# A change to a kernel

A Trainium2 kernel in Tile. Each change is traced through the code before it is run; then its result is given, and at the end why.

## The inputs

From the reference program:

~~~python
D_MODEL = 1024
BATCH = 1
SEQ = 512
DEPTH = 1
DILATED_GROUPS = ((128, 1), (512, 4), (2048, 16))
N_ATT_GROUPS = 3
ATT_HEADS_PER_GROUP = 4
ATT_HEAD_DIM = 128
ATT_WIDTH = N_ATT_GROUPS * ATT_HEADS_PER_GROUP * ATT_HEAD_DIM
ATT_OUT_WIDTH = ATT_HEADS_PER_GROUP * ATT_HEAD_DIM
ATT_Q_BLOCK = 128
ROPE_THETA = 500000.0
ROPE_DIMS = ATT_HEAD_DIM // 4
MLSTM_HEADS = 4
MLSTM_WIDTH = D_MODEL
MLSTM_HEAD_DIM = MLSTM_WIDTH // MLSTM_HEADS
MLSTM_CHUNK = 64
CONV_WIDTH = 4
D_FF = ((8 * D_MODEL // 3 + 127) // 128) * 128
RMS_EPS = 1e-6
COL_SIZES = (ATT_WIDTH, ATT_WIDTH, ATT_WIDTH, 2 * MLSTM_WIDTH, MLSTM_WIDTH, MLSTM_WIDTH,
             MLSTM_HEADS, MLSTM_HEADS, D_MODEL, D_MODEL)
IN_WIDTH = 3 * ATT_WIDTH + 4 * MLSTM_WIDTH + 2 * MLSTM_HEADS + 2 * D_MODEL
DEPTH_2 = 2
N_MIXERS = 2
N_HEADS = 16
HEAD_DIM = 64
N_KV_HEADS = 4
GROUP = N_HEADS // N_KV_HEADS
IDX_HEADS = 8
IDX_DIM = 64
TOPK_MAX = 256
Q_BLOCK = 128
ROPE_THETA_2 = 10000.0
CONV_WIDTH_2 = 3
def setup_inputs(seed=0):
    out = dict(first_inputs(seed))
    for name, value in second_inputs(seed + 1).items():
        if name != "x":
            out[name + "_2"] = value
    return out
def setup_inputs(seed=0):
    import zlib
    import numpy as np
    out = dict(_drawn_inputs(seed))
    spreads = {}
    factors = {'conv_b': 8.0,
     'mlstm_i_bias': 64.0,
     'ffn2_post_g': 3.201,
     'norm1_g_2': 6.359,
     'norm2_g_2': 8.0,
     'attn_q_norm_g_2': 8.0,
     'attn_k_norm_g_2': 8.0,
     'idx_k_ln_g_2': 8.0,
     'idx_k_ln_b_2': 8.0}
    for name, (base, spread) in spreads.items():
        noise = np.random.default_rng([zlib.crc32(name.encode()), seed]).standard_normal(out[name].shape)
        drawn = base * np.exp(spread * noise) if base else spread * noise
        out[name] = __import__('jax').numpy.asarray(drawn.astype(out[name].dtype))
    for name, factor in factors.items():
        out[name] = (out[name] * factor).astype(out[name].dtype)
    return out
~~~

## The kernel

This version passes the check below. Parts that the changes do not touch are left out, as marked.

~~~python
import math
from contextlib import ExitStack
import numpy as np
import concourse.bass as bass
import concourse.tile as tile
from concourse import mybir
from concourse._compat import with_exitstack
F32 = mybir.dt.float32
F32R = mybir.dt.float32r
BF = mybir.dt.bfloat16
I32 = mybir.dt.int32
AF = mybir.ActivationFunctionType
ALU = mybir.AluOpType
AX = mybir.AxisListType
P = 128
S = 512
D = 1024
ND = D // P
NT = S // P
DFF = 2816
EPS = 1e-6
NEG = -1e30
STAGES = ("ffn1", "mix", "ffn2", "dsa", "ffn3", "conv", "ffn4")
MIX_COLS = {}
# ... lines 25 to 29 left out
DSA_COLS = {"q": 0, "k": 1024, "v": 1280, "qi": 1536, "ki": 2048, "wi": 2112}
C_ID, C_INV, C_PERM, C_ZSEL, C_EXP, C_MASK, C_ROPC, C_ROPS, C_END = (
    0, 128, 130, 258, 458, 714, 1866, 2378, 2890)
C_KEEP = C_PERM
# ... lines 34 to 60 left out
class Weights:
    NRAW, NHL = 3, 4
    def __init__(self, nc, raw_pool, hl_pool, aside_pools, plan):
        self.nc, self.rp, self.hp, self.ap = nc, raw_pool, hl_pool, aside_pools
        self.units = []
        self.chunks = []
        for key, chunks, subs in plan:
            for i, sub, aside in subs:
                self.units.append((key, len(self.chunks) + i, sub, aside))
            self.chunks += chunks
        self.raw = {}
        self.parts = {}
        self.n_load = self.n_split = self.n_take = self.n_done = self.n_ring = 0
        self.pool_lo = False
    def load(self, n):
        for _ in range(n):
            self._load()
    def _load(self):
        src, kt, cols = self.chunks[self.n_load]
        t = self.rp.tile([P, kt, cols], F32, tag="raw", name=f"raw{self.n_load}")
        self.nc.sync.dma_start(t, src)
        self.raw[self.n_load] = t
        self.n_load += 1
    def _loads(self):
        whole = self.units[max(self.n_split - 1, 0)][1]
        while self.n_load < min(len(self.chunks), whole + self.NRAW):
            self._load()
    def pump(self, most=None):
        nc = self.nc
        todo = len(self.units) if most is None else most
        while self.n_split < min(len(self.units), self.n_done + 2 * self.NHL) and todo:
# ... lines 92 to 99 left out
            hi, lo = (p.tile(shape, F32R, tag=t, name=f"{t}{self.n_split}") for p, t in pools)
# ... lines 101 to 107 left out
    def take(self, key):
        if self.n_split <= self.n_take:
            self.pump()
        assert self.units[self.n_take][0] == key, (self.units[self.n_take][0], key)
        got = self.parts.pop(self.n_take)
        self.n_take += 1
        return got
    def done(self):
        self.n_ring -= not self.units[self.n_done][3]
        self.n_done += 1
        self.pump()
def chunk(w, k0, kt, c0, cols):
    return w[k0 * P:(k0 + kt) * P, c0:c0 + cols].rearrange("(k p) c -> p k c", p=P), kt, cols
def chunk_T(key, w, k0, kt, c0, cols):
    return key, [chunk(w, k0, kt, c0, cols)], [(0, (0, kt, c, min(c + P, cols)), False) for c in range(0, cols, P)]
def chunk_N(key, w, k0, kt, c0, cols):
    return key, [chunk(w, k0, kt, c0, cols)], [(0, (k, k + 2, 0, cols), False) for k in range(0, kt, 2)]
HALVES = ((0, 12), (12, 10))
def plan_out(key, w):
    plan = [chunk_T(key, w, 0, ND, c, 256) for c in range(0, D - 256, 256)]
    subs = [(0, (0, ND, 0, P), False)] + [(0, (k, k + ND // 2, P, 2 * P), True) for k in (0, ND // 2)]
    return plan + [(key, [chunk(w, 0, ND, D - 256, 256)], subs)]
def plan_ffn(n, wg, wu, wd, aside=True, first=False):
    plan = []
    for t0, nt in HALVES:
# ... lines 133 to 145 left out
def plan_mix(A):
    w = A["w_in"][0]
    C = MIX_COLS
# ... lines 149 to 155 left out
    def qk(n):
        return [chunk_T("mix", w, 0, ND, C["qk"] + o + 256 * n, 256) for o in (0, 1024)]
# ... lines 158 to 170 left out
def plan_dsa(A):
    w = A["attn_w_in_2"][0]
    C = DSA_COLS
    plan = [chunk_T("dsa", w, 0, ND, C["ki"], 72)]
    plan += [chunk_T("dsa", w, 0, ND, C["qi"] + 256 * c, 256) for c in range(2)]
    plan.append(chunk_T("dsa", w, 0, ND, C["k"], 256))
    plan += [chunk_T("dsa", w, 0, ND, C["q"] + 256 * c, 256) for c in range(4)]
    plan.append(chunk_T("dsa", w, 0, ND, C["v"], 256))
    return plan + plan_out("dsa", A["attn_w_out_2"][0])
def plan_conv(A):
    w = A["conv_w_in_2"][0]
    plan = []
    for d in range(0, ND, 2):
        for n in (1, 2, 0):
            plan.append(chunk_T("conv", w, 0, ND, D * n + P * d, 256))
    return plan + plan_out("conv", A["conv_w_out_2"][0])
@with_exitstack
def body(ctx: ExitStack, tc: tile.TileContext, A: dict, consts: bass.AP, out: bass.AP,
# ... lines 189 to 192 left out
    cp = ctx.enter_context(tc.tile_pool(name="cst", bufs=1))
    bp = ctx.enter_context(tc.tile_pool(name="big", bufs=1))
    rawp = ctx.enter_context(tc.tile_pool(name="raw", bufs=Weights.NRAW))
    hlp = ctx.enter_context(tc.tile_pool(name="hl", bufs=Weights.NHL))
    tp = ctx.enter_context(tc.tile_pool(name="tmp", bufs=4))
    sp = ctx.enter_context(tc.tile_pool(name="side", bufs=2))
    sp1 = ctx.enter_context(tc.tile_pool(name="side1", bufs=2))
    cl = ctx.enter_context(tc.tile_pool(name="col", bufs=8))
    pmm = ctx.enter_context(tc.tile_pool(name="pmm", bufs=4, space=bass.MemoryType.PSUM))
    pbg = ctx.enter_context(tc.tile_pool(name="pbg", bufs=1, space=bass.MemoryType.PSUM))
    uniq = [0]
    def nm(s):
        uniq[0] += 1
        return f"{s}_{uniq[0]}"
    def big(tag, dt=F32, shape=(P, S)):
        return bp.tile(list(shape), dt, tag=tag, name=nm(tag))
    def tmp(shape=(P, S), dt=F32):
        return tp.tile(list(shape), dt, tag="t", name=nm("t"))
    def side(tag, shape, dt=F32):
        return sp.tile(list(shape), dt, tag=tag, name=nm(tag))
    def colt(shape=(P, 4)):
        return cl.tile(list(shape), F32, tag="col", name=nm("col"))
    def pm():
        return pmm.tile([P, S], F32, tag="mm", name=nm("mm"))
    def pb(tag):
        return pbg.tile([P, 1024], F32, tag=tag, name=nm(tag))
    plan = []
    for st in stages:
        if st == "ffn1":
            plan += plan_ffn(st, A["ffn1_w_gate"][0], A["ffn1_w_up"][0], A["ffn1_w_down"][0], first=True)
        elif st == "ffn2":
            plan += plan_ffn(st, A["ffn2_w_gate"][0], A["ffn2_w_up"][0], A["ffn2_w_down"][0])
# ... lines 225 to 233 left out
    W = Weights(nc, rawp, hlp, (((sp, "ada_w"), (sp, "ada_w")), ((sp1, "wide"), (sp1, "wide"))), plan)
    pre = {"ffn1": "ffn1_pre_g", "mix": "mix_pre_g", "ffn2": "ffn2_pre_g"}
    cst = cp.tile([P, C_KEEP], F32, tag="cst", name="cst")
    nc.scalar.dma_start(cst, consts[:, 0:C_KEEP])
    ident = cst[:, C_ID:C_ID + P]
    g_rows = big("F2", F32, (ND, P))
    if stages[0] in pre:
# ... lines 241 to 244 left out
    for d in range(ND):
        xn.append(big(f"U{d}", F32, (P, NT, P)))
        nc.sync.dma_start(xn[d], A["x"][0, :, P * d:P * (d + 1)].rearrange("(j p) c -> p j c", p=P))
        W.load((0, 1, 0, 2)[d] if d < 4 else 0)
    dram = ctx.enter_context(tc.tile_pool(name="dram", bufs=1, space=bass.MemoryType.DRAM))
    inv_col, sgn_col = cst[:, C_INV:C_INV + 1], cst[:, C_INV + 1:C_INV + 2]
    ones = cp.tile([P, P], F32, tag="ones", name="ones")
    nc.vector.memset(ones, 1.0)
    mhalf = cp.tile([P, 4], F32, tag="mhalf", name="mhalf")
    nc.vector.memset(mhalf, -0.5)
    masks = cp.tile([P, 1152], BF, tag="masks", name="masks")
    rowsA, rowsB = big("F0", F32, (P, P)), big("F1", F32, (P, P))
    at = 0
# ... lines 258 to 274 left out
    gb = cp.tile([P, 1], F32, tag="gb", name="gb")
# ... lines 276 to 278 left out
    cA = cp.tile([P, P], F32, tag="cA", name="cA")
    cB = cp.tile([P, 76], F32, tag="cB", name="cB")
    g_cols = cp.tile([P, ND], F32, tag="g_cols", name="g_cols")
    ps = pb("A")
    nc.tensor.transpose(ps[:, 0:ND], g_rows, ident[0:ND, 0:ND])
    nc.vector.tensor_copy(g_cols, ps[:, 0:ND])
    def gcol(n, d, n_cols=1):
        c = colA[n] + d
        return cA[:, c:c + n_cols]
    half_post = {}
    X = [big(f"X{d}") for d in range(ND)]
    table = [None]
    def act(o, i, f, **kw):
        want = "nle" if f in (AF.Exp, AF.Ln) else "silu" if f == AF.Silu else "sig" if f == AF.Sigmoid else "sin" if f == AF.Sin else None
        if want is not None and want != table[0]:
            if want == "nle":
                nc.scalar.preload_act_table_set("natural_log_exp_and_others")
            table[0] = want
        nc.scalar.activation(o, i, f, **kw)
    csilu = cp.tile([P, ND], F32, tag="csilu", name="csilu")
    def parameters():
        for rows, cols in ((rowsA, cA), (rowsB, cB)):
            ps = pb("B")
            nc.tensor.transpose(ps[:, :P], rows, ident)
            nc.vector.tensor_copy(cols, ps[:, :cols.shape[1]])
        for n in ("ffn1_post_g", "ffn2_post_g"):
            half_post[n] = cp.tile([P, ND], F32, tag="h" + n, name="h" + n)
            nc.vector.tensor_scalar(half_post[n], gcol(n, 0, ND), 0.5, None, op0=ALU.mult)
        act(csilu, cB[:, 64:72], AF.Silu)
        nc.gpsimd.dma_start(masks, consts[:, C_MASK:C_MASK + 1152])
        yield
    class Sums:
        def __init__(self, idle=False):
            self.acc = self.r = None
            self.idle = pm() if idle else None
            self.n = [0, 0]
            self.rest = {}
            self.work = {}
        def square(self, t, h=None):
            c = cols_of(h)
            if self.n[h or 0] == 0:
                self.acc = self.acc or side("acc", (P, S))
                sq = self.acc
            else:
                sq = side("sq", (P, S))
            nc.scalar.activation(sq[:, c], t[:, c], AF.Square)
            for i in (0, 1) if h is None else (h,):
                self.n[i] += 1
            return sq
        def add(self, t, final, eng=None, h=None, sq=None):
            c = cols_of(h)
            sq = sq or self.square(t, h)
            if self.idle and h == 0:
                self.to_columns(self.idle, [(j, sq, final) for j in (0, 1)], sq is self.acc)
            elif final:
                self.rest[h] = sq
            elif sq is not self.acc:
                (eng or nc.vector).tensor_tensor(self.acc[:, c], self.acc[:, c], sq[:, c], op=ALU.add)
        def to_columns(self, ps, todo, start=True):
            for i, (j, t, stop) in enumerate(todo):
                nc.tensor.matmul(ps[:, P * j:P * (j + 1)], t[:, P * j:P * (j + 1)], ones, start=start and i == 0,
                                 stop=stop, skip_group_check=True)
        def gather(self, h=None):
            blocks = range(NT) if h is None else range(2 * h, 2 * h + 2)
            rest = {j: self.rest.get(j // 2, self.rest.get(None)) for j in blocks}
            todo = [(j, self.acc, rest[j] is None) for j in blocks]
            todo += [(j, rest[j], True) for j in blocks if rest[j] is not None]
            if self.idle and h == 0:
                ps = self.idle
            else:
                ps = pb("B" if h else "A")
                self.to_columns(ps, todo)
            v, y = colt(), colt()
            c = slice(blocks[0], blocks[-1] + 1)
            nc.vector.tensor_scalar(v[:, c], ps[:, P * blocks[0]:P * blocks[-1] + 1:P], 1.0 / D, EPS,
                                    op0=ALU.mult, op1=ALU.add)
            nc.gpsimd.tensor_tensor(y[:, c], v[:, c], mhalf[:, c], op=ALU.pow)
            self.work[h] = ps, blocks, c, v, y
        def root(self, h=None):
            _, _, c, v, y = self.work[h]
            z = colt()
            self.r = self.r or colt()
            nc.vector.tensor_tensor(z[:, c], y[:, c], y[:, c], op=ALU.mult)
            nc.vector.scalar_tensor_tensor(z[:, c], v[:, c], -0.5, z[:, c], op0=ALU.mult, op1=ALU.mult)
            nc.vector.scalar_tensor_tensor(self.r[:, c], z[:, c], 1.5, y[:, c], op0=ALU.add, op1=ALU.mult)
        def spread(self, h=None):
            ps, blocks = self.work[h][:2]
            if ps is self.idle:
                ps = pb("A")
            for j in blocks:
                nc.tensor.matmul(ps[:, S + P * j:S + P * (j + 1)], self.r[:, j:j + 1].to_broadcast([P, P]),
                                 ident, start=True, stop=True)
            return ps[:, S:2 * S]
    def cols_of(h):
        return slice(0, S) if h is None else slice(256 * h, 256 * h + 256)
    def mm3(ps, whi, wlo, hhi, hlo, start, stop):
        nc.tensor.matmul(ps, whi, hhi, start=start, stop=False)
        nc.tensor.matmul(ps, whi, hlo, start=False, stop=False)
        nc.tensor.matmul(ps, wlo, hhi, start=False, stop=stop)
    side_work = []
    slow_work = []
    deferred = []
    def step():
        todo, deferred[:] = deferred[:], []
        for f in todo:
            f()
        while side_work:
            try:
                next(side_work[0])
                break
            except StopIteration:
                side_work.pop(0)
    def slow_step():
        if slow_work:
            try:
                next(slow_work[0])
            except StopIteration:
                slow_work.pop(0)
    def finish_side():
        while side_work or deferred:
            step()
    midway = []
    def one_T(key, rhs, m=P):
        hi, lo = W.take(key)
        ps = pm()
        n = len(rhs)
        for k in range(n):
            mm3(ps[:m], hi[:, k, :], lo[:, k, :], rhs[k][0], rhs[k][1], k == 0, k == n - 1)
            if k == n // 2 - 1 and midway:
                midway.pop(0)()
        return ps
    def follow(*then):
        for f in then:
            if callable(f):
                f()
    beside = []
    opening = []
    def proj_T(key, n, rhs, evac, group=0, m=P, late=None, got=None, end=None):
        K = len(rhs)
# ... lines 418 to 421 left out
            def products(c, ks, h):
                (hi, lo), ps, t = parts[c], pss[c], cols_of(h)
                for k in ks:
                    mm3(ps[:hi.shape[2], t], hi[:, k, :], lo[:, k, :], rhs[k][0][:, t], rhs[k][1][:, t],
                        k == 0, k == K - 1)
# ... lines 427 to 469 left out
                def products(ps, ks, h):
                    t = cols_of(h)
                    for k in ks:
                        (hi, lo), kk = two[k // (K // 2)], k % (K // 2)
                        mm3(ps[:, t], hi[:, kk, :], lo[:, kk, :], rhs[k][0][:, t], rhs[k][1][:, t], k == 0, k == K - 1)
# ... lines 475 to 499 left out
    def in_halves(sums, make, between=None):
        todo = [lambda: sums.gather(1), lambda: sums.root(1)]
        Rs = big("R")
        def second():
            for _ in half_maker(sums, make, 1, Rs):
                pass
# ... lines 506 to 513 left out
    def half_maker(sums, make, h, Rs):
        R = sums.spread(h)
# ... lines 516 to 528 left out
    def proj_N(key, kt, lhs, evac, mids=()):
        pss = [pm() for _ in range(NT)]
        for k0 in range(0, kt, 2):
            hi, lo = W.take(key)
            order = [(k, j) for k in range(k0, k0 + 2) for j in range(NT)]
            if k0 + 2 == kt:
                order = [(k, j) for j in range(NT) for k in range(k0, k0 + 2)]
            for k, j in order:
                ahi, alo = lhs(k, j)
# ... lines 538 to 544 left out
            if k0 + 2 < kt:
                W.done()
        for j in range(NT):
            evac(j, pss[j])
        W.done()
    def split(hi, lo, src):
        nc.scalar.copy(hi, src)
        nc.vector.tensor_tensor(lo, src, hi.bitcast(F32), op=ALU.subtract)
    def h_tiles():
        return [(big(f"H{d}", F32R), big(f"L{d}", F32R)) for d in range(ND)]
    xs = [Sums()]
    def x_square(d, h=None, idle=False):
        if d == 0 and not h and any(xs[0].n):
            xs[0] = Sums(idle)
        return xs[0].square(X[d], h)
    def x_done(d, h=None, soon=True, sq=None):
        sq = sq or x_square(d, h)
        xs[0].add(X[d], d == ND - 1 and (soon or h == 1), nc.gpsimd if d < 7 or h is not None else nc.vector, h, sq)
    def gain_only(n, first=False):
        H = h_tiles()
        def make(d, h=None):
            hi, lo = H[d]
            g, t = g_cols[:, d:d + 1] if first else gcol(n, d), cols_of(h)
            nc.scalar.activation(hi[:, t], X[d][:, t], AF.Copy, scale=g)
            return lambda: nc.vector.scalar_tensor_tensor(lo[:, t], X[d][:, t], g, hi.bitcast(F32)[:, t],
                                                          op0=ALU.mult, op1=ALU.subtract)
        return H, make
    def to_sbuf(ps, tag):
        t = big(tag)
        nc.scalar.copy(t, ps)
        return t
    left_over = []
    def times_norm(out, a, d, t, R, Rs):
        if d % 2:
            nc.gpsimd.tensor_tensor(out, a, Rs[:, t], op=ALU.mult)
        else:
            nc.vector.tensor_tensor(out, a, R[:, t], op=ALU.mult)
    def normed(gains, shift):
        H = h_tiles()
        def make(d, h, R, Rs):
            t = cols_of(h)
            hi, lo = H[d]
            xr = tmp()[:, t]
            times_norm(xr, X[d][:, t], d, t, R, Rs)
            yield
            nc.vector.tensor_scalar(xr, xr, gains(d), shift(d), op0=ALU.mult, op1=ALU.add)
            nc.scalar.copy(hi[:, t], xr)
            yield
            nc.vector.tensor_tensor(lo[:, t], xr, hi.bitcast(F32)[:, t], op=ALU.subtract)
        in_halves(xs[0], make, left_over)
        return H
    def ffn(key, H, late, down, end, closing=None):
        R = None
        def got(ps):
            nonlocal R
            R = to_sbuf(ps, "R")
# ... lines 601 to 621 left out
            def products(ps, parts, ks, h=None):
                t = cols_of(h)
                for k in ks:
                    (hi, lo), kk = parts[k // kh], k % kh
                    mm3(ps[:, t], hi[:, kk, :], lo[:, kk, :], acts[k][0][:, t], acts[k][1][:, t], k == 0, k == nt - 1)
# ... lines 627 to 659 left out
    def post_norm(F, sums, gains, more=None):
        def make(d, h, R, Rs):
            t = cols_of(h)
            times_norm(F[d][:, t], F[d][:, t], d, t, R, Rs)
            yield
            nc.vector.scalar_tensor_tensor(X[d][:, t], F[d][:, t], gains(d), X[d][:, t], op0=ALU.mult, op1=ALU.add)
            lo = more(d, h) if more else None
            square = x_square(d, h, not more)
            yield
            if lo:
                lo()
            x_done(d, h, not more, square)
# ... lines 672 to 688 left out
        def go_on():
            next(second)
        left_over.extend([go_on] * 4 + [lambda: (next(second), next(second, None))])
    def ffn_block1(n, H, following):
        F = [None] * ND
        sums = Sums()
        def down(half, d, ps, h=None):
            t = cols_of(h)
            if half == 0:
                F[d] = big(f"F{d}")
                nc.scalar.copy(F[d], ps)
            else:
                nc.vector.tensor_tensor(F[d][:, t], F[d][:, t], ps[:, t], op=ALU.add)
                return lambda: sums.add(F[d], d == ND - 1, nc.gpsimd if d < 7 else nc.vector, h)
        def closing():
            while slow_work:
                slow_step()
                yield
            if not following and "dsa" in stages:
                yield from modulation_end()
# ... lines 709 to 713 left out
    arow = cp.tile([P, P], F32, tag="arow", name="arow")
    brow = []
    modc = cp.tile([P, 96], F32, tag="modc", name="modc")
    gsc = cp.tile([P, 4, ND], F32, tag="gsc", name="gsc")
    def modulation(layers=(0, 1)):
        todo = [(layer, cg, k) for layer in layers for cg in range(8) for k in range(ND)]
        loaded = {}
        def load(i):
            if i < len(todo):
                layer, cg, k = todo[i]
                loaded[i] = side("ada_w", (P, 768))
                nc.gpsimd.dma_start(loaded[i], A["ada_w_2"][layer, k * P:(k + 1) * P, 768 * cg:768 * (cg + 1)])
        waiting = []
        def reduce(layer, cg, acc):
            ps = pb("A")
            nc.tensor.matmul(ps[0:1, 0:512], ones[:, 0:1], acc[:, 0:512], start=True, stop=True)
            nc.tensor.matmul(ps[0:1, 512:768], ones[:, 0:1], acc[:, 512:768], start=True, stop=True)
            for h in range(2):
                row = side("sq", (P, S))
                nc.scalar.copy(row[0:1, 0:384], ps[0:1, 384 * h:384 * (h + 1)])
                r0 = 48 * layer + 6 * cg + 3 * h
                nc.scalar.dma_start(arow[r0:r0 + 3, :], row[0:1, 0:384])
        load(0)
        for i, (layer, cg, k) in enumerate(todo):
            load(i + 1)
            w = loaded.pop(i)
            if k == 0:
                acc = sp1.tile([P, 768], F32, tag="wide", name=nm("wide"))
# ... lines 742 to 755 left out
    def modulation_end():
        br = tmp((96, P))
        nc.vector.tensor_tensor(br, arow[0:96], brow[0], op=ALU.add)
        yield
        ps = pm()
        nc.tensor.transpose(ps[:, 0:96], br, ident[0:96, 0:96])
        nc.vector.tensor_copy(modc, ps[:, 0:96])
        for layer in range(2):
            for i, n in enumerate(("norm1_g_2", "norm2_g_2")):
                sc = modc[:, 48 * layer + 24 * i + 8:48 * layer + 24 * i + 16]
                nc.vector.scalar_tensor_tensor(gsc[:, 2 * layer + i, :], sc, 1.0,
                                               gcol(n, ND * layer, ND), op0=ALU.add, op1=ALU.mult)
    def mod(layer, what, d):
        c = 48 * layer + 8 * what + d
        return modc[:, c:c + 1]
    def ada_norm(layer, i):
        return normed(lambda d: gsc[:, 2 * layer + i, d:d + 1], lambda d: mod(layer, 3 * i, d))
    def gated(layer, i):
        def add(d, ps, h=None):
            t = cols_of(h)
            nc.vector.scalar_tensor_tensor(X[d][:, t], ps[:, t], mod(layer, 3 * i + 2, d), X[d][:, t],
                                           op0=ALU.mult, op1=ALU.add)
        return add
    final_stage = stages[-1]
    leaving, ripe = [], []
    def leave():
        if ripe:
            give(*ripe.pop(0))
        ripe.extend(leaving)
        leaving.clear()
    def give(d, h=None):
        ps = pb("B" if h != 1 else "A")
        js = range(NT) if h is None else range(2 * h, 2 * h + 2)
        for j in js:
            nc.tensor.transpose(ps[:, P * j:P * (j + 1)], X[d][:, P * j:P * (j + 1)], ident)
        o = tmp((P, NT, P))[:, js[0]:js[-1] + 1]
        nc.scalar.copy(o, ps[:, P * js[0]:P * (js[-1] + 1)])
        nc.sync.dma_start(out[0, P * js[0]:P * (js[-1] + 1), P * d:P * (d + 1)].rearrange("(j p) c -> p j c", p=P), o)
    def ffn_block2(key, layer, is_last):
        H = ada_norm(layer, 1)
        add = gated(layer, 1)
        def down(half, d, ps, h=None):
            add(d, ps, h)
            if half:
                if is_last:
                    leaving.append((d, h))
                else:
                    return lambda: x_done(d, h)
# ... lines 804 to 806 left out
    def conv_block(layer):
        H = ada_norm(layer, 0)
        add = gated(layer, 0)
        Z = [(big(f"U{2 * i}", F32R), big(f"U{2 * i + 1}", F32R)) for i in range(ND)]
# ... lines 811 to 824 left out
                nc.vector.scalar_tensor_tensor(y[:, 1:], t[:, :S - 1], w[1], y[:, 1:], op0=ALU.mult, op1=ALU.add)
                nc.vector.scalar_tensor_tensor(y[:, 2:], t[:, :S - 2], w[0], y[:, 2:], op0=ALU.mult, op1=ALU.add)
                hold[i] = y
            else:
                y = hold.pop(i)
                nc.vector.tensor_tensor(y, y, ps, op=ALU.mult)
                split(*Z[d], y)
        proj_T("conv", 24, H, evac, group=4)
        def evac_out(d, ps, h=None):
            add(d, ps, h)
            return lambda: x_done(d, h)
        proj_T("conv", ND, Z, evac_out, end=lambda: xs[0])
    def rstd_wide(out, v, t, scale, bias):
        act(t, v, AF.Ln, scale=scale, bias=bias)
        act(out, t, AF.Exp, scale=-0.5)
    def mixer(H, following):
        xsum = xs[0]
        keep = dram.tile([ND, P, S], F32, name="keep_x")
        ropc, rops = big("rc"), big("rs")
        nc.scalar.dma_start(ropc[0:32, :], consts[0:32, C_ROPC:C_ROPC + S])
        nc.scalar.dma_start(rops[0:32, :], consts[0:32, C_ROPS:C_ROPS + S])
        acol = cp.tile([P, NT, 4], F32, tag="acol", name="acol")
        gates_out = {}
        def gate_rows():
            z = gates[32:36]
            t1, t2 = side("sq", (P, S)), side("sq", (P, S))
            e, u = t1[32:36], t2[32:36]
            t3 = side("acc", (P, S))
            l = t3[32:36]
            nc.scalar.activation(u, z, AF.Abs)
            act(e, u, AF.Exp, scale=-1.0)
            nc.vector.tensor_scalar(u, e, 1.0, None, op0=ALU.add)
            act(l, u, AF.Ln)
            nc.vector.scalar_tensor_tensor(e, u, 1.0, e, op0=ALU.subtract, op1=ALU.subtract)
            yield
            nc.vector.reciprocal(u, u)
            nc.vector.tensor_tensor(e, e, u, op=ALU.mult)
            nc.vector.tensor_tensor(l, l, e, op=ALU.subtract)
            lf = t2[0:4]
            nc.vector.scalar_tensor_tensor(u, z, 0.0, l, op0=ALU.min, op1=ALU.subtract)
            nc.vector.tensor_copy(lf, u)
            yield
            one = t3[0:4]
            nc.vector.memset(one, 1.0)
            Fr, a = t1[0:4], gates[0:4]
            nc.vector.tensor_tensor_scan(Fr, one, lf, 0.0, op0=ALU.mult, op1=ALU.add)
            nc.vector.tensor_tensor(a, a, Fr, op=ALU.subtract)
            M = t2[0:4]
            nc.vector.tensor_tensor_scan(M, one, a, 0.0, op0=ALU.mult, op1=ALU.max)
            yield
            gio = gates_out["t"] = big("rc")
            nc.vector.tensor_scalar(gio[0:4], M, -1.0, None, op0=ALU.mult)
            nc.vector.tensor_tensor(Fr, Fr, M, op=ALU.add)
            act(Fr, Fr, AF.Exp, scale=-1.0)
            nc.vector.tensor_copy(gio[32:36], Fr)
            ps = pb("A")
            for j in range(NT):
                nc.tensor.transpose(ps[:, 4 * j:4 * j + 4], a[:, P * j:P * (j + 1)], ident[0:4, 0:4])
            nc.vector.tensor_copy(acol, ps[:, 0:16].rearrange("p (j h) -> p j h", h=4))
            yield
        va = {}
        R = None
        rcol = cp.tile([P, 2, 4], F32, tag="rcol", name="rcol")
        def norms(ps):
            nonlocal R
            R = to_sbuf(ps, "R")
            for d in range(ND):
                nc.sync.dma_start(keep[d], X[d])
            nc.vector.tensor_copy(rcol[:, 0], xsum.r)
            ps = pb("B")
            for r in range(4):
                nc.tensor.transpose(ps[:, P * r:P * (r + 1)], R[:, r:S:4], ident)
            nc.vector.tensor_copy(rcol[:, 1], ps[:, 0:S:P])
        wg_raw = tmp((P, ND, 8))
        nc.scalar.dma_start(wg_raw, A["w_in"][0][:, MIX_COLS["i"]:MIX_COLS["i"] + 8].rearrange("(k p) c -> p k c", p=P))
        att = [(big(f"F{2 * i}", F32R), big(f"F{2 * i + 1}", F32R)) for i in range(4)]
        QK = {}
        def att_heads(hh):
            q, k = QK[hh][:3], QK[hh][3:]
            vc = slice(P * hh, P * (hh + 1))
            sc = P ** -0.5
            def scores(r):
                ps = pb("A")
                rs = slice(P * r, P * (r + 1))
                nc.tensor.matmul(ps[:, 0:512], q[0][:, rs], k[0], start=True, stop=True)
                nc.tensor.matmul(ps[:, 512:640], q[1][:, rs], k[1][:, rs], start=True, stop=True)
                nc.tensor.matmul(ps[:, 640:768], q[2][:, rs], k[2][:, rs], start=True, stop=True)
                pr = side("ada_w", (P, 768))
                m0, m, l = colt((P, 1)), colt((P, 1)), colt((P, 1))
# ... lines 914 to 922 left out
            def transposed(pr):
                ps = pb("B")
                for b in range(6):
                    nc.tensor.transpose(ps[:, P * b:P * (b + 1)], pr[:, P * b:P * (b + 1)], ident)
                pt = sp1.tile([P, 768], F32, tag="wide", name=nm("wide"))
                nc.scalar.copy(pt, ps[:, 0:768])
                return ps[:, 768:896], pt
            def values(r, ps, pt):
                vs = [va[0, x] for x in range(4)] + [va[1, r], va[2, r]]
                for b, v in enumerate(vs):
                    nc.tensor.matmul(ps, v[:, vc], pt[:, P * b:P * (b + 1)], start=(b == 0), stop=(b == 5))
                hi, lo = att[hh]
                nc.scalar.copy(hi[:, r:S:4], ps)
                nc.vector.tensor_tensor(lo[:, r:S:4], ps, hi.bitcast(F32)[:, r:S:4], op=ALU.subtract)
# ... lines 937 to 996 left out
        def evac_ga(d, ps):
            part[d] = big(f"X{d}")
            nc.vector.tensor_tensor(part[d], ps, R, op=ALU.mult)
        proj_T("mix", ND, H, evac_ga)
        def att_gates():
            for d in range(ND):
                act(part[d], part[d], AF.Sigmoid)
                if d % 2:
                    yield
        side_work.append(att_gates())
        qk = {}
        def qk_tile(n, i, is_k):
            o = 4 * n + i + 2 * is_k
            return big(f"U{o}" if o < 12 else f"U{o + 8}")
        def evac_qk(n):
            def evac(c, ps):
                is_k, i = c // 2, c % 2
                t = 8 * is_k + 2 * n + i
                x, y = tmp(), qk_tile(n, i, is_k)
                w = [cB[:, 16 * j + t:16 * j + t + 1] for j in range(4)]
                b = gcol("conv_b", t)
                nc.vector.tensor_tensor(x, ps, R, op=ALU.mult)
                nc.scalar.activation(y, x, AF.Identity, scale=w[3], bias=b)
                for sh in (1, 2, 3):
                    nc.vector.scalar_tensor_tensor(y[:, sh:], x[:, :S - sh], w[3 - sh], y[:, sh:],
                                                   op0=ALU.mult, op1=ALU.add)
                qk[n, is_k, i] = y
            return evac
        vm = {}
        ml_raw = {}
        W.pool_lo = True
        proj_T("mix", 4, H, evac_qk(0))
        def mlstm_head(n):
            q = [qk[n, 0, 0], qk[n, 0, 1]]
            k = [qk[n, 1, 0], qk[n, 1, 1]]
            sel = ident[0:4, n:n + 1].to_broadcast([4, P])
            sel2 = ident[32:36, 32 + n:33 + n].to_broadcast([4, P])
            gio = gates_out["t"]
            ps = pb("A")
            nc.tensor.matmul(ps[:, 0:S], sel, gio[0:4], start=True, stop=True)
            nc.tensor.matmul(ps[:, S:2 * S], sel2, gio[32:36], start=True, stop=True)
            E0, E1 = side("ada_w", (P, 768)), side("ada_w", (P, 768))
            em = side("sq", (P, S))
            where = [(E0, 0), (E1, 0), (E0, 512), (E1, 384)]
            for j in range(NT):
                t, o = where[j]
                act(t[:, o:o + S - P * j], ps[:, P * j:S], AF.Exp, bias=acol[:, j, n:n + 1])
                nc.gpsimd.affine_select(t[:, o:o + P], t[:, o:o + P], pattern=[[1, P]], base=0,
                                        channel_multiplier=-1, compare_op=ALU.is_ge, fill=0.0)
            nc.scalar.copy(em, ps[:, S:2 * S])
            yield
            for i in range(2):
                for is_k in range(2):
                    act(qk[n, is_k, i], qk[n, is_k, i], AF.Silu)
            yield
            if n > 1:
                yield
            def score(ps, o, j):
                for i in range(2):
                    nc.tensor.matmul(ps[:, o:o + S - P * j], k[i][:, P * j:P * (j + 1)], q[i][:, P * j:],
                                     start=(i == 0), stop=(i == 1))
            def weigh(t, ps):
                nc.vector.scalar_tensor_tensor(t, ps, 1.0 / 16.0, t, op0=ALU.mult, op1=ALU.mult)
# ... lines 1060 to 1072 left out
            for i in range(2):
                c0 = 256 * (n % 2) + P * i
                for j in range(NT):
                    t, o = where[j]
                    nc.tensor.matmul(num[:, S * i + P * j:S * (i + 1)], vm[n // 2, j][:, c0:c0 + P],
                                     t[:, o:o + S - P * j], start=(j == 0), stop=(j == NT - 1))
            for j in range(NT):
                t, o = where[j]
                nc.tensor.matmul(den[:, P * j:], ones, t[:, o:o + S - P * j], start=(j == 0), stop=(j == NT - 1))
            ab = side("sq", (P, S))
            nc.scalar.activation(ab, den, AF.Abs)
# ... lines 1084 to 1092 left out
            ps = pb("A")
            nc.tensor.matmul(ps[:, 0:S], ones, s0, start=True, stop=True)
            nc.vector.tensor_tensor(em, em, ps[:, 0:S], op=ALU.add)
            act(s1, em, AF.Ln, scale=1.0 / 256.0)
# ... lines 1097 to 1106 left out
        for g in range(2):
            for j in range(NT):
                vm[g, j] = big(f"U{12 + 4 * g + j}")
            proj_N("mix", ND, lambda k, j: (H[k][0][:, P * j:P * (j + 1)], H[k][1][:, P * j:P * (j + 1)]),
# ... lines 1111 to 1117 left out
        def sig(c, ps):
            s = gated_by[c] = tmp()
            nc.vector.tensor_tensor(s, ps, R, op=ALU.mult)
            act(s, s, AF.Sigmoid)
        proj_T("mix", ND, att, lambda d, ps: nc.vector.tensor_tensor(part[d], part[d], ps, op=ALU.mult))
        ML = [None] * ND
# ... lines 1124 to 1132 left out
            def tag(j, is_k):
                o = 4 * n + j + 2 * is_k
                return f"U{o}" if o < 12 else f"U{o + 8}"
# ... lines 1136 to 1143 left out
            def evac_ml(c, ps):
                d = dp + c
                s = gated_by.pop(c)
                nc.vector.tensor_tensor(s, s, ps, op=ALU.mult)
                e = nc.vector if d >= ND - 2 else nc.gpsimd
                e.tensor_tensor(part[d], part[d], s, op=ALU.add)
            def merge(some):
                for d in some:
                    merged[d] = (big(f"H{d}", F32R), big(f"L{d}", F32R))
                    split(*merged[d], part[d])
                    X[d] = big(f"X{d}")
                    nc.sync.dma_start(X[d], keep[d])
# ... lines 1156 to 1159 left out
        F = [None] * ND
        sums = Sums()
        def evac_out(d, ps, h=None):
            t = cols_of(h)
            if not h:
                F[d] = big(f"F{d}")
            nc.scalar.copy(F[d][:, t], ps[:, t])
            return lambda: sums.add(F[d], d == ND - 1, nc.gpsimd if d < 7 else nc.vector, h)
# ... lines 1168 to 1172 left out
    def angles():
        pos = big("F0", I32)
        nc.gpsimd.dma_start(pos, A["positions_2"].to_broadcast([P, S]))
        ang, k = big("F1"), big("F2")
        nc.vector.tensor_copy(ang, pos)
        nc.vector.tensor_scalar(ang, ang, inv_col, None, op0=ALU.mult)
        cos, sin = big("rc"), big("rs")
        magic = 12582912.0
        two_pi = 2.0 * math.pi
# ... lines 1182 to 1203 left out
    def newton(y, v, scale, t):
        nc.vector.tensor_tensor(t, y, y, op=ALU.mult)
        nc.vector.scalar_tensor_tensor(t, v, -0.5 * scale, t, op0=ALU.mult, op1=ALU.mult)
        nc.vector.scalar_tensor_tensor(y, t, 1.5, y, op0=ALU.add, op1=ALU.mult)
    def dsa_block(layer):
        some = sp1.tile([P, 768], F32, tag="wide", name="dsa_consts")
        nc.scalar.dma_start(some[:, 0:C_MASK - C_ZSEL], consts[:, C_ZSEL:C_MASK])
        H = ada_norm(layer, 0)
# ... lines 1212 to 1219 left out
            def rest():
                nc.gpsimd.tensor_tensor(t, t, sin[0:n], op=ALU.mult)
                def last():
                    nc.vector.tensor_tensor(out, out, t, op=ALU.add)
                    if then:
                        then()
                deferred.append(last)
            deferred.append(rest)
        QI = [big(f"U{i}") for i in range(4)]
        kiA, kiB = big("U4"), big("U5")
        KZ = [(big(f"U{6 + 2 * g}"), big(f"U{7 + 2 * g}")) for g in range(4)]
        def zeros(a, b):
            nc.gpsimd.memset(a[64:128], 0.0)
            nc.gpsimd.memset(b[0:64], 0.0)
        def evac_qi(c, ps):
            raw = tmp()
            nc.scalar.copy(raw, ps)
            rope(QI[c], raw)
            zeros(*KZ[c])
        ready = []
        wcol = cp.tile([P, P], F32, tag="arow", name="wcol")[:, 0:8 * NT].rearrange("p (j h) -> p j h", h=8)
        def evac_ki(c, ps):
# ... lines 1242 to 1245 left out
            def rest():
                both = pb("A")
                pw, p1 = both[:, 0:S], both[:, S:2 * S]
                for j in range(NT):
                    nc.tensor.transpose(pw[:, 72 * j:72 * (j + 1)], raw[0:72, P * j:P * (j + 1)], ident[0:72, 0:72])
                nc.tensor.matmul(p1[0:64], ones[0:64, 0:64], x, start=True, stop=True)
                nc.vector.scalar_tensor_tensor(x, p1[0:64], -1.0 / 64, x, op0=ALU.mult, op1=ALU.add)
                nc.vector.tensor_scalar(wcol, pw[:, 0:288].rearrange("p (j c) -> p j c", c=72)[:, :, 64:72],
# ... lines 1254 to 1256 left out
                def more():
                    p2 = pb("A")[:, 0:S]
                    nc.tensor.matmul(p2[0:64], ones[0:64, 0:64], v, start=True, stop=True)
                    nc.vector.tensor_scalar(v, p2[0:64], 1.0 / 64, EPS, op0=ALU.mult, op1=ALU.add)
                    act(y, v, AF.Ln)
# ... lines 1262 to 1266 left out
                    def last():
                        nc.scalar.copy(kiA[0:64], x)
                        nc.scalar.copy(kiB[64:128], x)
                        deferred.append(lambda: deferred.append(lambda: ready.append(True)))
                    rope(x, z, 64, last)
                deferred.append(more)
            deferred.append(rest)
        proj_T("dsa", 5, H, lambda c, ps: evac_qi(c - 1, ps) if c else evac_ki(c, ps), group=4)
        sel = [None] * NT
        sel_t = big("U22", BF, (P, 2, S))
        sel_u = big("U23", BF, (P, 2, S))
        sel[0] = masks[:, 896:1024]
        TAKEN = -3e38
        marks = {}
        def score(*heads):
            parts = []
            for j, h in heads:
# ... lines 1284 to 1287 left out
                for i in range(2):
                    ps = both[:, S * i:S * i + n] if both is not None else pm()[:, 0:n]
                    nc.tensor.matmul(ps, QI[h // 2][:, P * j:P * (j + 1)], (kiA, kiB)[i][:, 0:n],
                                     start=True, stop=True)
                    parts.append((j, h + i, ps))
            for j, h, ps in parts:
# ... lines 1294 to 1307 left out
        PLAN = ((6, 0), (6, 0), (4, 4), (0, 4), (0, 4), (0, 4))
        to_score = [(j, h) for j in (1, 2, 3) for h in (0, 2, 4, 6)]
        def select():
            def some_scores():
                if ready and to_score:
                    score(*[to_score.pop(0) for _ in range(min(2, len(to_score)))])
            def rounds(j, n):
                sc = marks[j][:, 0:P * (j + 1)]
                for _ in range(n):
                    m8 = colt((P, 8))
                    nc.vector.max(m8, sc)
                    yield
                    nc.vector.match_replace(sc, m8, sc, TAKEN)
                    yield
            def some_rounds(*many):
                todo = [rounds(*x) for x in many if x[1]]
                while todo:
                    todo = [x for x in todo if next(x, True) is None]
            def taken(j):
                sel[j] = sel_t[:, j - 1] if j < 3 else sel_u[:, 0]
                n = P * (j + 1)
                nc.vector.tensor_scalar(sel[j][:, 0:n], marks[j][:, 0:n], -2e38, NEG, op0=ALU.is_gt, op1=ALU.mult)
            while len(to_score) > 8:
                some_scores()
# ... lines 1332 to 1345 left out
        def squares(t, ps, start, stop):
            sq = side("acc", (P, S))
            nc.scalar.activation(sq, ps, AF.Square)
            def add():
                nc.tensor.matmul(ss[0:20, 0:S] if t >= 2 else ss[0:20, S:2 * S], zsel[:, t, :], sq,
                                 start=start, stop=stop)
            deferred.append(add)
        kraw = [big("F5"), big("F0")]
        def evac_k(c, ps):
# ... lines 1355 to 1358 left out
            def rest():
                v, y = tmp()[0:4], sp1.tile([P, 768], F32, tag="wide", name=nm("wide"))[0:4, 0:S]
# ... lines 1361 to 1364 left out
                def copies(g):
                    (a, b), o = KZ[g], kraw[g // 2][64 * (g % 2):64 * (g % 2) + 64]
                    nc.scalar.copy(a[0:64], o)
                    nc.scalar.copy(b[64:128], o)
                    if g < 3:
                        deferred.append(lambda: copies(g + 1))
                def more():
                    for t in range(2):
                        p1 = pm()
                        nc.tensor.matmul(p1, kexp[t], y, start=True, stop=True)
                        o, z = kraw[t], side("ada_w", (P, 768))[:, 0:S]
                        nc.vector.tensor_tensor(z, o, p1, op=ALU.mult)
                        rope(o, z, then=(lambda: copies(0)) if t else None)
                deferred.append(more)
            deferred.append(lambda: deferred.append(lambda: deferred.append(rest)))
        side_work.append(select())
        W.pool_lo = True
        proj_T("dsa", 2, H, evac_k)
        Q = [big(f"U{14 + i}") for i in range(8)]
        def evac_q(c, ps):
            raw = side("ada_w", (P, 768))[:, 0:S]
            nc.scalar.activation(raw, ps, AF.Copy, scale=cB[:, 72:73])
            squares(2 + c, ps, c == 0, c == 7)
            rope(Q[c], raw)
        V = [big("F6"), big("F7")]
        def evac_v(c, ps):
            raw = tmp()
            nc.scalar.copy(raw, ps)
            def rest():
                pt = pm()
                for j in range(NT):
                    nc.tensor.transpose(pt[:, P * j:P * (j + 1)], raw[:, P * j:P * (j + 1)], ident)
                for jj in range(2):
                    nc.scalar.copy(V[jj].rearrange("p (j c) -> p j c", j=2)[:, :, P * c:P * (c + 1)],
                                   pt[:, 256 * jj:256 * (jj + 1)].rearrange("p (j c) -> p j c", j=2))
            deferred.append(rest)
        rows, rq = big("F4"), big("R", F32, (P, 80))
        def sums_out():
            step()
            nc.scalar.copy(rows[0:20], ss[0:20, 0:S])
        def roots():
            ps = pm()
            for j in range(NT):
                nc.tensor.transpose(ps[:, 20 * j:20 * (j + 1)], rows[0:20, P * j:P * (j + 1)], ident[0:20, 0:20])
            v, t = tmp(), tmp()
            nc.vector.tensor_scalar(v[:, 0:80], ps[:, 0:80], 1.0 / 64, EPS, op0=ALU.mult, op1=ALU.add)
            act(t[:, 0:80], v[:, 0:80], AF.Ln)
            act(rq, t[:, 0:80], AF.Exp, scale=-0.5)
            newton(rq, v[:, 0:80], 1.0, t[:, 0:80])
            nc.vector.tensor_scalar(rq, rq, -(64.0 ** -0.5), None, op0=ALU.mult)
# ... lines 1415 to 1418 left out
        O = [(big(f"H{i}", F32R), big(f"L{i}", F32R)) for i in range(8)]
        units = [(j, hp) for hp in range(8) for j in (1, 2)] + [(j, hp) for hp in range(8) for j in (3, 0)]
        probs, trans = {}, {}
        def scores(u):
# ... lines 1423 to 1425 left out
            for i in range(2):
                ps = pm()
                nc.tensor.matmul(ps[:, 0:n], Q[hp][:, P * j:n], KZ[hp // 2][i][:, 0:n], start=True, stop=True)
                pss.append(ps)
            prs, l = [], colt((P, 2))
            for i in range(2):
                pr = (tmp() if u % 2 else side(("acc", "sq")[i], (P, S)))[:, 0:n]
                m = colt((P, 1))
                c = 20 * j + 4 + 2 * hp + i
                nc.vector.tensor_tensor_reduce(pr, pss[i][:, 0:n], sel[j][:, 0:n], rq[:, c:c + 1], 3e38, ALU.add,
                                               ALU.min, m)
                act(pr, pr, AF.Exp, scale=-1.0, bias=m, accum_out=l[:, i:i + 1])
                prs.append(pr)
            probs[u] = prs, l
        def divided(u):
            prs, l = probs[u]
            nc.vector.reciprocal(l, l)
            for i, pr in enumerate(prs):
                nc.gpsimd.tensor_scalar(pr, pr, l[:, i:i + 1], 0.0, op0=ALU.mult, op1=ALU.add)
        def transposed(u):
            j, hp = units[u]
            n = P * (j + 1)
            ps = pb("AB"[u % 2])
            trans[u] = []
            for i, pr in enumerate(probs.pop(u)[0]):
                for b in range(j + 1):
                    nc.tensor.transpose(ps[:, S * i + P * b:S * i + P * (b + 1)], pr[:, P * b:P * (b + 1)], ident)
            for i in range(2):
                pt = side("ada_w", (P, 768)) if i else sp1.tile([P, 768], F32, tag="wide", name=nm("wide"))
                nc.scalar.copy(pt[:, 0:n], ps[:, S * i:S * i + n])
                trans[u].append(pt)
        def values(u):
# ... lines 1458 to 1461 left out
            for b in range(j + 1):
                for i in range(2):
                    nc.tensor.matmul(ob[64 * i:64 * i + 64, 0:P],
                                     V[b // 2][:, 256 * (b % 2) + 64 * kv:256 * (b % 2) + 64 * kv + 64],
                                     pts[i][:, P * b:P * (b + 1)], start=(b == 0), stop=(b == j))
            t = slice(P * j, P * (j + 1))
            nc.scalar.copy(O[hp][0][:, t], ob[:, 0:P])
            nc.vector.tensor_tensor(O[hp][1][:, t], ob[:, 0:P], O[hp][0].bitcast(F32)[:, t], op=ALU.subtract)
        for u in range(len(units) + 5):
# ... lines 1471 to 1476 left out
            if u < len(units):
                while sel[units[u][0]] is None:
                    step()
                scores(u)
# ... lines 1481 to 1484 left out
        def evac_out(d, ps, h=None):
            add(d, ps, h)
            return lambda: x_done(d, h)
        proj_T("dsa", ND, O, evac_out, group=4, end=lambda: xs[0])
    H, make = gain_only(pre[stages[0]], True) if stages[0] in pre else (None, None)
    los = {}
    def turned(d, ps):
        for j in range(NT):
            nc.tensor.transpose(ps[:, P * j:P * (j + 1)], xn[d][:, j], ident)
        return ps
    def copied(d, ps):
        nc.vector.tensor_copy(X[d], ps)
    def rounded(d):
        if make:
            los[d] = make(d)
    def remains(*ds):
        for d in ds:
            los.pop(d, lambda: None)()
# ... lines 1503 to 1516 left out
    def second_half(d, tag):
        both = pb(tag)
# ... lines 1519 to 1526 left out
        else:
            for i in range(4, ND):
                x_done(i)
    W.pool_lo = True
    first_half()
    W.pool_lo = False
# ... lines 1533 to 1546 left out
    for n, st in enumerate(stages):
        following = pre.get(stages[n + 1]) if n + 1 < len(stages) else None
        if st in ("ffn1", "ffn2"):
# ... lines 1550 to 1553 left out
            H = ffn_block1(st, H, following)
        elif st == "mix":
            H = mixer(H, following)
# ... lines 1557 to 1579 left out
_INS = ['x', 'ffn1_pre_g', 'ffn1_w_gate', 'ffn1_w_up', 'ffn1_w_down', 'ffn1_post_g', 'mix_pre_g',
# ... lines 1581 to 1586 left out
def build(inputs, first=0, last=len(STAGES)):
# ... lines 1588 to 1590 left out
    for name in _INS:
        a = np.ascontiguousarray(inputs[name])
        arrays[f"in_{name}_dram"] = a
        A[name] = nc.dram_tensor(f"in_{name}_dram", a.shape, mybir.dt.from_np(a.dtype), kind="ExternalInput").ap()
    arrays["consts_dram"] = shape_constants()
    consts = nc.dram_tensor("consts_dram", arrays["consts_dram"].shape, F32, kind="ExternalInput").ap()
    out = nc.dram_tensor("out_0_dram", (1, S, D), F32, kind="ExternalOutput").ap()
# ... lines 1598 to 1600 left out
def kernel(**inputs):
    from concourse.bass_utils import run_bass_kernel_spmd
    nc, arrays = build(inputs)
    r = run_bass_kernel_spmd(nc, [arrays], core_ids=[0])
    return r.results[0]["out_0_dram"]
~~~

## The check

Each version is built for the chip and then run in the instruction-level simulator with its race detector on. The run must end, and the outputs must be finite and agree with the reference within bounds. A version can fail by a data race, a semaphore race, a deadlock, NaN or inf, wrong values, a read of memory that it has not written, or a refusal by the build. The simulator fills memory that was never written with NaN and refuses most reads of bytes that still belong to an earlier tile. Tile gives a tile its slot at its first write; tiles of one tag take their slots in the order in which the code first writes them, while other ready work may be reordered; a deadlock over slots is found when the kernel is built. The race detector takes semaphore waits and drains, with what follows from them, as order. Queue order serves between TensorE's matmuls and transposes, except in the row-tile case below; on another engine it does not order a compute instruction's write after an earlier compute instruction's read, whatever the distance. It also counts as data races, when nothing orders them, two engines on one PSUM bank and 32-partition quadrant, reads included; two matmuls from different row tiles of one tiling mode into one bank and quadrant; and two Pool instructions in which different Q7 cores both read or both write the same 16 partitions, the cores being counted from each operand's start partition. A wait on an engine's compute instruction covers its earlier compute instructions. Most reads of SBUF or PSUM bytes last written under another tensor's name are refused, padding included.

## Change 1, to the kernel above

~~~diff
--- before.py
+++ after.py
@@ -366,8 +366,7 @@
             if ps is self.idle:
                 ps = pb("A")
             for j in blocks:
-                nc.tensor.matmul(ps[:, S + P * j:S + P * (j + 1)], self.r[:, j:j + 1].to_broadcast([P, P]),
-                                 ident, start=True, stop=True)
+                nc.tensor.transpose(ps[:, S + P * j:S + P * (j + 1)], self.r[:, j:j + 1].to_broadcast([P, P]), ident)
             return ps[:, S:2 * S]
     def cols_of(h):
         return slice(0, S) if h is None else slice(256 * h, 256 * h + 256)
@@ -843,8 +842,8 @@
         ropc, rops = big("rc"), big("rs")
         nc.scalar.dma_start(ropc[0:32, :], consts[0:32, C_ROPC:C_ROPC + S])
         nc.scalar.dma_start(rops[0:32, :], consts[0:32, C_ROPS:C_ROPS + S])
-        acol = cp.tile([P, NT, 4], F32, tag="acol", name="acol")
-        gates_out = {}
+        gcols = cp.tile([P, 3, NT, 4], F32, tag="acol", name="acol")
+        acol = gcols[:, 0]
         def gate_rows():
             z = gates[32:36]
             t1, t2 = side("sq", (P, S)), side("sq", (P, S))
@@ -872,15 +871,19 @@
             M = t2[0:4]
             nc.vector.tensor_tensor_scan(M, one, a, 0.0, op0=ALU.mult, op1=ALU.max)
             yield
-            gio = gates_out["t"] = big("rc")
+            gio = big("rc")
             nc.vector.tensor_scalar(gio[0:4], M, -1.0, None, op0=ALU.mult)
             nc.vector.tensor_tensor(Fr, Fr, M, op=ALU.add)
             act(Fr, Fr, AF.Exp, scale=-1.0)
             nc.vector.tensor_copy(gio[32:36], Fr)
             ps = pb("A")
             for j in range(NT):
-                nc.tensor.transpose(ps[:, 4 * j:4 * j + 4], a[:, P * j:P * (j + 1)], ident[0:4, 0:4])
-            nc.vector.tensor_copy(acol, ps[:, 0:16].rearrange("p (j h) -> p j h", h=4))
+                t = slice(P * j, P * (j + 1))
+                nc.tensor.transpose(ps[:, 4 * j:4 * j + 4], a[:, t], ident[0:4, 0:4])
+                for i in range(2):
+                    o = 16 * (i + 1) + 4 * j
+                    nc.tensor.transpose(ps[:, o:o + 4], gio[32 * i:32 * i + 4, t], ident[32 * i:32 * i + 4, 32 * i:32 * i + 4])
+            nc.vector.tensor_copy(gcols, ps[:, 0:48].rearrange("p (i j h) -> p i j h", i=3, h=4))
             yield
         va = {}
         R = None
@@ -1029,12 +1032,11 @@
         def mlstm_head(n):
             q = [qk[n, 0, 0], qk[n, 0, 1]]
             k = [qk[n, 1, 0], qk[n, 1, 1]]
-            sel = ident[0:4, n:n + 1].to_broadcast([4, P])
-            sel2 = ident[32:36, 32 + n:33 + n].to_broadcast([4, P])
-            gio = gates_out["t"]
             ps = pb("A")
-            nc.tensor.matmul(ps[:, 0:S], sel, gio[0:4], start=True, stop=True)
-            nc.tensor.matmul(ps[:, S:2 * S], sel2, gio[32:36], start=True, stop=True)
+            for i in range(2):
+                for j in range(NT):
+                    o = S * i + P * j
+                    nc.tensor.transpose(ps[:, o:o + P], gcols[:, i + 1, j, n:n + 1].to_broadcast([P, P]), ident)
             E0, E1 = side("ada_w", (P, 768)), side("ada_w", (P, 768))
             em = side("sq", (P, S))
             where = [(E0, 0), (E1, 0), (E0, 512), (E1, 384)]
~~~

### Trace

1. Hunks.
- Hunk 1, `spread`: the fp32 matmul (`self.r` column broadcast as stationary operand, `ident` moving) becomes a PE transpose of the same broadcast. Output `ps[:, S + P*j : S + P*(j+1)]`, second bank of a `pb` tile.
- Hunk 2, `mixer`: `acol` [P,4,4] becomes the view `gcols[:, 0]` of `gcols` [P,3,4,4], tag "acol", pool `cp`; `gates_out` removed.
- Hunk 3, `gate_rows`: `gio` becomes local. Per `j`, three transposes into `pb("A")` columns 0:48, with operands at partitions 0:4, 0:4 and 32:36. One VectorE copy into `gcols`.
- Hunk 4, `mlstm_head`: two selector matmuls become eight transposes of broadcast columns of `gcols`, into both banks of `pb("A")`.

2. Hunk 1, values. The old result was `lhsT.T @ ident` with `lhsT[p, m] = r[p, j]`, so `out[m, n] = r[n, j]`. The transpose of `in[p, c] = r[p, j]` gives `out[c, p] = r[p, j]`. Both agree. For h=0, j=0,1 write columns 512:768; for h=1, j=2,3 write 768:1024. Nothing accumulates in this bank, since each old matmul had `start=True, stop=True`. The Trainium skill, "PSUM — Partial Sum Buffer", states that such a start clears written-bits over the 2 KiB bank holding the output and leaves data alone. Columns 512:1024 fp32 are bytes 2048:4096, the second bank, so the sums from `to_columns` in columns 0:512 and the blocks already written keep their values.

3. Hunk 1, legality. Input fp32 in SBUF, output fp32 in PSUM, 128 partitions, 128 columns, inside one bank. Is a zero-step input legal for a transpose? The Trainium skill, "TensorE: Matmul & The Clock Gate", describes a transpose as a matmul with the data as one operand and the identity as the other. Whether the builder checks the step of that operand is not printed, and the Trainium skill does not say. This stays open as a small chance of refusal. All operands start at partition 0 with K=128, like the neighbouring `to_columns` matmuls, so no second row tile appears here.

4. Hunk 2. `gcols` holds 48 fp32, 192 bytes a partition against 64 before; growth is small, no sum is formed. `acol[:, j, n:n + 1]` is still a [P,1] bias. It is written under the name "acol" by `tensor_copy(gcols, ...)`, which covers all 48 columns. Uses of `gates_out` in omitted lines (`values_and_gates`, `mlstm_head`) cannot be seen.

5. Hunk 3, loop by hand. `ps = pb("A")` is [P,1024] fp32, two banks; columns 0:512 are the first.
- j=0: `a[:, 0:128]` to columns 0:4 (input partitions 0:4); i=0, o=16, `gio[0:4]` to 16:20; i=1, o=32, `gio[32:36]` with `ident[32:36, 32:36]` to 32:36.
- j=1: columns 4:8, 20:24, 36:40.
- j=2: columns 8:12, 24:28, 40:44.
- j=3: columns 12:16, 28:32, 44:48.
The columns are disjoint and fill 0:48. The rearrange `(i j h)` with i=3, h=4 gives column 16i+4j+h, which matches. `gio[0:4]` and `gio[32:36]` are written in full by `tensor_scalar` and `tensor_copy` before the loop, so no unwritten rows are read. `ident[32:36, 32:36]` is a 4x4 identity. Values are right.

6. Hunk 3, row tiles. Do these twelve transposes share a bank and quadrant across row tiles? Each output covers 128 partitions, so all four quadrants, and columns 0:48 are bytes 0:192 of the first bank. Every transpose contracts over 4 partitions, so all use the same 32-row tiling mode. The TensorE page takes the row tile from the partition at which the operands start: the `a` and `gio[0:4]` transposes sit at row 0, the `gio[32:36]` transposes at row 32. The sequence on TensorE is row 0, 0, 32, 0, 0, 32, and so on.

7. What could order them? They write disjoint columns of one tile, so there is no data dependency between any two. The check accepts queue order between TensorE instructions except across row tiles. Waits on VectorE are examined next: the first transpose waits for the writer of `a`, the second for `tensor_scalar(gio[0:4], ...)`, the third for `tensor_copy(gio[32:36], Fr)`. These waits order each transpose after VectorE work. The chain `Fr += M`, `act(Fr, Exp)`, `tensor_copy` depends on no TensorE instruction of this loop, so the third transpose is not ordered after the completion of the first two. The j=1 transpose into 4:8 follows the row-32 transpose with nothing new to wait for. Tile gives two TensorE instructions on one tile queue order only. The Trainium skill, "PSUM — Partial Sum Buffer", states that different row tiles cannot access one bank at the same time, that software must synchronise them, and that such writes into one bank and quadrant gave a collision error or wrong sums. Disjoint columns do not help. The conflict is present on every schedule: whatever order the scheduler picks, row-0 and row-32 writes land in this bank with no semaphore between them.

8. Why did the old code escape? The old loop used only `ident[0:4, 0:4]`, row 0. The old `mlstm_head` pair did use rows 0 and 32, but wrote `ps[:, 0:S]` and `ps[:, S:2 * S]`, two different banks. The change moves the row-32 work into the bank of the row-0 work.

9. Hunk 4. i=0: o=0, 128, 256, 384, from `gcols[:, 1, j, n]`, which is -M of head n at token 128j+p. The output is `out[c, p] = -M[n, 128j+p]`, equal to the old `sel.T @ gio[0:4]`. i=1: o=512 to 896, from `gcols[:, 2, j, n]`, equal to the old second matmul. Readers `ps[:, P * j:S]` and `ps[:, S:2 * S]` find every column written. All operands start at partition 0 with K=128, one row tile. The readers are both ScalarE, after TensorE writes that Tile tracks on the tile. The zero-step question of step 3 applies again.

10. Removed waits. The old matmuls waited on the writers of `gio`; the new transposes wait on the `gcols` copy, provided `gate_rows` is traced first, which the existing read of `acol` in the same function already needed. `gio` (tag "rc", one slot) is now released after the twelve transposes, earlier than before, so the later `cos = big("rc")` waits less; no slot cycle is added.

11. Weighing. Values and coverage hold in all four hunks. A refusal of the broadcast input to the transpose would come first in time, but no printed line supports it and it remains only possible. The row-tile conflict in `gate_rows`, first bank of `pb("A")`, follows from the printed lines and is certain on every schedule. The forecast is a data race reported at the `gio[32:36]` transpose against its row-0 neighbours.

Verdict before the run: it fails with a data race (chance of passing: 7 in 100).

### Result

The version failed with a data race.

~~~text
PsumBankConflict: PSUM bank conflict (core 0): PE WRITE(A_618_5382) and the earlier PE WRITE(A_618_5382) both use PSUM bank 4, partitions 0-31, and nothing orders them: the earlier instruction is PE instruction #3169 and engine PE is only synchronized with PE instructions through #3143. PSUM collision: two Tensor Engine matmuls from different row tiles (stationary operands at SBUF partitions 0 and 32, tiling mode 32x128) write the same PSUM bank quadrant (partitions 0-127 and 0-127) without ordering. The PE array runs different row tiles of one tiling mode concurrently; on trn2 this is NRT error 1004 (PSUM_COLLISION) at 4 or more fp32 columns per matmul and silently wrong sums at 1-2 columns.
Prior Instruction I-5384 :  PE Matmult wait:S[DVE_49]>=510 out=[dt.float32@A_618_5382_set+16:[[1024, 128], [1, 4]]] in=[dt.float32@cst_87_set:[[130, 4], [1, 4]], dt.float32@rc_617_5377_set:[[512, 4], [1, 128]]] start_tensor_calc=True stop_tensor_calc=True is_transpose=True tile_size=(32, 128) tile_position=(0, 0) 
Current Instruction I-5385 :  PE Matmult wait:S[DVE_49]>=512 out=[dt.float32@A_618_5382_set+32:[[1024, 128], [1, 4]]] in=[dt.float32@cst_87_set+4192:[[130, 4], [1, 4]], dt.float32@rc_617_5377_set+16384:[[512, 4], [1, 128]]] start_tensor_calc=True stop_tensor_calc=True is_transpose=True tile_size=(32, 128) tile_position=(32, 0) 
~~~

## Trying a fix

Steps 6 and 7 found it: I-5384 reads `gio[0:4]` at row 0 into column 16 of `A_618_5382`, and I-5385 reads `gio[32:36]` at row 32 into column 32, both in bank 4. The repair can supply one row tile; `Fr` already holds those values at partitions 0:4.

~~~diff
--- before.py
+++ after.py
@@ -876,12 +876,10 @@
             nc.vector.tensor_tensor(Fr, Fr, M, op=ALU.add)
             act(Fr, Fr, AF.Exp, scale=-1.0)
-            nc.vector.tensor_copy(gio[32:36], Fr)
             ps = pb("A")
             for j in range(NT):
                 t = slice(P * j, P * (j + 1))
-                nc.tensor.transpose(ps[:, 4 * j:4 * j + 4], a[:, t], ident[0:4, 0:4])
-                for i in range(2):
-                    o = 16 * (i + 1) + 4 * j
-                    nc.tensor.transpose(ps[:, o:o + 4], gio[32 * i:32 * i + 4, t], ident[32 * i:32 * i + 4, 32 * i:32 * i + 4])
+                for i, row in enumerate((a, gio[0:4], Fr)):
+                    o = 16 * i + 4 * j
+                    nc.tensor.transpose(ps[:, o:o + 4], row[:, t], ident[0:4, 0:4])
             nc.vector.tensor_copy(gcols, ps[:, 0:48].rearrange("p (i j h) -> p i j h", i=3, h=4))
             yield
~~~

All twelve transposes now start at SBUF partition 0, so queue order between them suffices. They still fill columns 0:48 in the order that the `gcols` copy reads. `Fr` keeps its "sq" slot until its last transpose, but those transposes need no later "sq" tile, so a slot cycle is unlikely. The build accepted the broadcast transposes. What remains is a fault in `mlstm_head` that the early stop may have hidden; its operands all start at row 0. Chance of passing: 88 in 100.

The patched version passed the check.

The pass confirms that moving the third operand to `Fr` at row 0 cures the race in the simulator; the patched version was not run on a chip. One row tile was not the only possible repair: placing the row-32 transposes in a separate PSUM bank would also have removed the conflict. No ordering is added, and the change's aim stays whole: only the copy into `gio[32:36]` goes. In exchange `Fr` holds its "sq" slot until the last transpose. The hunks in `spread` and `mlstm_head` ran only together with this one, so neither is proven alone.

## Why change 1 failed

The deciding rule is in the Trainium skill, "PSUM — Partial Sum Buffer": TensorE writes from different row tiles of one tiling mode must not meet unordered in one bank and quadrant, and software has to separate them. Before the change, two banks protected the row-32 work in `mlstm_head`. A chip would be harmed: that page measures error 1004 at 4 or more fp32 columns per matmul, the width here (chip not run).

The trace in hindsight. The forecast was right, by the true cause: steps 6 and 7 decided it, and they hold. The doubt of steps 3 and 9, a refusal of the broadcast input to a transpose, is settled for the build and the simulator, since the patched version keeps those lines; the chip is not run. Step 4's note on `gates_out` and step 10's condition that `gate_rows` is traced first rested on left-out lines; the patched version's pass closes both.

To carry over. When a change adds or moves matmuls or transposes that contract over fewer than 128 partitions and whose operands start at different partitions (here 4 partitions, at 0 and 32), compute the PSUM bank and quadrants of each output. Disjoint columns in one bank and quadrant and TensorE queue order do not separate row tiles of one tiling mode; separate banks do, so does a semaphore wait that orders one write after the other's completion, and so does bringing the operands to one start partition, which leaves a single row tile.
